# A change to a kernel

A Trainium2 kernel in raw Bass. Each change is traced through the code before it is run; then its result is given, and at the end why.

## The inputs

From the reference program:

~~~python
D_MODEL = 1024
BATCH = 1
SEQ = 256
DEPTH = 2
CTX_LEN = 256
GRID_W = 64
Q_BLOCK = 128
ROPE_THETA = 10000.0
EPS = 1e-6
F_GROUPS = 4
F_GROUP_DIM = 128
F_WIDTH = F_GROUPS * F_GROUP_DIM
MLA_HEADS = 8
MLA_Q_RANK = 256
MLA_KV_RANK = 256
MLA_NOPE_DIM = 64
MLA_ROPE_DIM = 32
MLA_QK_DIM = MLA_NOPE_DIM + MLA_ROPE_DIM
MLA_V_DIM = 64
MLA_WIDTH = MLA_HEADS * MLA_V_DIM
GQA_HEADS = 8
GQA_KV_HEADS = 2
GQA_GROUP = GQA_HEADS // GQA_KV_HEADS
GQA_HEAD_DIM = 64
GQA_WIDTH = GQA_HEADS * GQA_HEAD_DIM
GQA_KV_WIDTH = GQA_KV_HEADS * GQA_HEAD_DIM
N_BRANCHES = 3
D_FF = 4 * D_MODEL
N_MOD = 6
KV_COLS = MLA_KV_RANK + MLA_ROPE_DIM + 2 * GQA_KV_WIDTH
KV_SPLITS = (MLA_KV_RANK, MLA_KV_RANK + MLA_ROPE_DIM, MLA_KV_RANK + MLA_ROPE_DIM + GQA_KV_WIDTH)
REST_SPLITS = (F_WIDTH, F_WIDTH + MLA_Q_RANK, F_WIDTH + MLA_Q_RANK + GQA_WIDTH)
IN_COLS = KV_COLS + F_WIDTH + MLA_Q_RANK + GQA_WIDTH + N_BRANCHES * D_MODEL
D_FF_2 = 2816
NSA_HEADS = 8
NSA_GROUPS = 2
NSA_DH = 64
def setup_inputs(seed=0):
    out = dict(first_inputs(seed))
    for name, value in second_inputs(seed + 1).items():
        if name != "x":
            out[name + "_2"] = value
    return out
def setup_inputs(seed=0):
    import zlib
    import numpy as np
    out = dict(_drawn_inputs(seed))
    spreads = {}
    factors = {'ctx': 6.179,
     'b_ada': 4.541,
     'b_gate': 8.0,
     'mla_q_g': 8.0,
     'mla_kv_g': 8.0,
     'w_uq': 5.197,
     'w_uk': 5.846,
     'gqa_q_g': 8.0,
     'gqa_k_g': 8.0,
     'cmp_pos_k_2': 4.296,
     'gla_a_b_2': 2.969}
    for name, (base, spread) in spreads.items():
        noise = np.random.default_rng([zlib.crc32(name.encode()), seed]).standard_normal(out[name].shape)
        drawn = base * np.exp(spread * noise) if base else spread * noise
        out[name] = __import__('jax').numpy.asarray(drawn.astype(out[name].dtype))
    for name, factor in factors.items():
        out[name] = (out[name] * factor).astype(out[name].dtype)
    return out
~~~

## The kernel

This version passes the check below. Parts that the changes do not touch are left out, as marked.

~~~python
from contextlib import ExitStack, contextmanager
import concourse.bass as bass
from concourse import mybir
F32 = mybir.dt.float32
F32R = mybir.dt.float32r
ALU = mybir.AluOpType
ACT = mybir.ActivationFunctionType
AX = mybir.AxisListType.X
P = 128
D = 1024
KD = D // P
CTX, SEQ = 256, 256
TOK = CTX + SEQ
# ... lines 14 to 18 left out
HEADS, NOPE, ROPE, HD = 8, 64, 32, 64
# ... lines 20 to 28 left out
GH, DV, CHUNK = 4, 256, 64
# ... lines 30 to 34 left out
ADA_FIRST = 8
# ... lines 36 to 63 left out
def shape_constants():
# ... lines 65 to 69 left out
    c["pair"] = (i[:, None] // HD == i[None, :] // HD).astype(np.float64)
    def rotation(n):
        r = np.zeros((P, P))
        for m in range(P):
            half = n // 2
            if m % n < half:
                r[m + half, m] = -1.0
            else:
                r[m - half, m] = 1.0
        return r
    c["rot32"], c["rot64"] = rotation(ROPE), rotation(HD)
# ... lines 81 to 88 left out
    rows = np.repeat(np.arange(SEQ // grid_w), grid_w).astype(np.float32)
    cols = np.tile(np.arange(grid_w), SEQ // grid_w).astype(np.float32)
    for d_rot in (ROPE, HD):
        n = d_rot // 4
        freqs = np.float32(10000.0) ** (-np.arange(n, dtype=np.float32) / np.float32(n))
        a = np.concatenate([rows[:, None] * freqs, cols[:, None] * freqs], axis=-1).astype(np.float32)
# ... lines 95 to 100 left out
    c["eps64"] = np.full((P, 1), HD * EPS)
# ... lines 102 to 122 left out
            hot[k] = b == k
        return hot
    toeplitz = one_hot(255 - np.arange(512))
# ... lines 126 to 133 stand in the diff
        self.count = {}
        self.regs = []
        self.bank = 0
# ... lines 137 to 144 left out
    def next(self, name, n=1):
        self.count[name] = self.count.get(name, 0) + n
        return self.value(name)
    def take(self):
        b = self.bank
        self.bank = (b + 1) % BANKS
        return b, self.next(f"bank{b}")
    def again(self, b):
        return b, self.next(f"bank{b}")
    def last(self):
        b = (self.bank - 1) % BANKS
        return b, self.value(f"bank{b}")
    def panel(self):
        n = self.next("panel")
        assert self.kind() == "d"
# ... lines 160 to 162 left out
    def whole_panel(self):
        n = self.next("panel")
        assert self.kind() == "a"
        slot = (self.count["panel"] - 1) % SLOTS
        return slot, self.value("panel", SLOTS - 1, SLOTS), n
    def kind(self, ahead=0):
        j = self.count.get("panel", 0) - 1 + ahead
        return RING[j] if j < PANELS_1 else "d"
# ... lines 171 to 181 left out
        before = dict(self.count)
# ... lines 183 to 190 left out
class Chip:
    def __init__(self, nc, ctx):
# ... lines 193 to 211 left out
        at = 2 * KD * SEQ
# ... lines 213 to 232 left out
        self.ps = ctx.enter_context(nc.psum_tensor("ps", [P, BANKS, 512], F32))
# ... lines 234 to 237 left out
        self.bank_done = [sem(f"bank_done{b}") for b in range(BANKS)]
        self.bank_read = [sem(f"bank_read{b}") for b in range(BANKS)]
        self.sem = {name: sem(name) for name in (
# ... lines 241 to 244 left out
            "mods_ready", "squared_qk", "normed", "latent_rounded", "rstd_ready", "roped", "row_max", "prob_ready",
# ... lines 246 to 251 left out
    def area(self, at, *dims, rounded=False):
        n = 1
        for d in dims:
            n *= d
        v = (self.arena_r if rounded else self.arena)[:, at:at + n]
        if len(dims) == 1:
            return v
        names = "abcd"[:len(dims)]
        return v.rearrange(f"p ({' '.join(names)}) -> p {' '.join(names)}", **dict(zip(names[1:], dims[1:])))
    def split(self, hi, lo, *dims):
        return self.area(hi, *dims, rounded=True), self.area(lo, *dims, rounded=True)
    def moved(self, result):
        return self.bank_read[result[0]], result[1]
    def col(self, name):
        at, n = CONST[name]
        return self.const[:, at:at + n]
    def vec(self, name, j):
        t, r, _ = VEC[name]
# ... lines 270 to 279 left out
def cut(v, *at):
    return v[0][at], v[1][at]
ALL = slice(None)
# ... lines 283 to 289 stand in the diff
SQ, MEAN, STD, PLAIN = 0, 4096, 4608, 5120
HID, HID_HI, HID_SLOTS = 0, 4 * KD * TOK, 4
A2, A2_HI, SILU2, PLAIN2, SQ2, STD2 = 0, 5632, 11264, 12288, 16400, 18448
# ... lines 293 to 300 left out
XN, VN, TABLE, HOT, HOTC, BIAS_ROW = 0, 4096, 9216, 9344, 9856, VM
BIAS_TAKE = 14
SH1, SC1, G1, SH2, SC2, G2 = (KD * j for j in range(6))
HALVES = [(0, CTX), (CTX, TOK)]
N_VEC = len(VEC) + 2
PER_BANK = {f"bank{b}": 31 for b in range(BANKS)}
PER_LAYER = {**PER_BANK, "panel": PANELS_2, "squared": 3 * KD, "h_ready": 4 * KD, "act2_split": FT, "small_in": 48, "blocks_split": 2,
             "cmp_prob": 1, "nsa_prob": HEADS, "ob_squared": KD, "oa_split": 1, "ob_split": 2, "merged": 4}
# ... lines 309 to 326 stand in the diff
        S, ps, area = k.sem, k.ps, k.area
        ident, ones, pair = k.col("ident"), k.col("ones"), k.col("pair")
        block = ctx.enter_context(nc.Block())
        kr, kg = area(KR, TOK), area(KG, TOK)
        vg, fin = area(VG, 4, P), area(FIN, 4, TOK)
# ... lines 332 to 338 stand in the diff
        ckv_split, cq_split = k.split(CKV_HI, CKV_LO, 2, TOK), k.split(CQ_HI, CQ_LO, 2, TOK)
        rstd_kv, rstd_cq = k.rstd[:, 0:4], k.rstd[:, 4:8]
# ... lines 341 to 346 left out
        branch_split = [k.split(hi, lo, 4, TOK) for hi, lo in ((FIN_HI, FIN), (OM_HI, OM), (OG_HI, OG))]
# ... lines 348 to 352 left out
        kcmp, vcmp, hidk = area(KCMP, NCMP), area(VCMP, 2, HD), area(HIDK, 2, 2 * NCMP)
# ... lines 354 to 361 left out
        at = CONST["cos32"][0]
# ... lines 363 to 365 left out
        at = CONST["pair"][0]
# ... lines 367 to 378 left out
        def modulated(sc, sh, halves):
            return lambda kt: [(slice(*HALVES[s]), k.mods[:, sc + kt, s:s + 1], k.mods[:, sh + kt, s:s + 1])
# ... lines 381 to 392 left out
        def _(sp):
# ... lines 394 to 399 left out
            def load(s, parts):
                for j, (dst, src) in enumerate(parts):
# ... lines 402 to 404 left out
            def at(s, off, rows, cols):
                return k.ring[s][:, off:off + rows * cols].rearrange("p (k n) -> p k n", k=rows)
            def rows(w, r0=0, n=None):
# ... lines 408 to 421 left out
            for name, (t, r, n) in VEC.items():
# ... lines 423 to 425 left out
                if name in ("gqa_q_g", "gqa_k_g"):
                    for half in range(2):
                        sp.dma_start(vn[r:r + n, t, half * HD:(half + 1) * HD], src).then_inc(S["vec_in"], 16)
# ... lines 429 to 438 left out
            def modulations(first, n):
                for j in range(first, first + n):
                    ada(j // (MODS // 2), j % (MODS // 2) * 256)
            def project(l):
                w_in = rows(W["w_in"][l:l + 1])
# ... lines 444 to 457 left out
                for c in (0, 2):
                    s = slot()
                    v = at(s, 0, KD, 256)
                    load(s, [(v[:, :, j * P + a * HD:j * P + a * HD + HD],
                              w_in[:, :, 1312 + (4 * a + c + j) * HD:1312 + (4 * a + c + j + 1) * HD])
# ... lines 463 to 465 left out
                load(s, [(at(s, 0, 2, 512), rows(W["w_uk"][l:l + 1])), (at(s, 1024, 2, 512), rows(W["w_uv"][l:l + 1]))])
# ... lines 467 to 470 left out
                load(s, [(at(s, 1536, 2, 256), rows(W["w_uk"][l:l + 1])[:, :, 0:256])] + [(uqn[:, t], uq[:, t, :, 0:NOPE]) for t in range(2)]
# ... lines 472 to 479 left out
            def mix_and_mlp(l):
                lay = slice(l, l + 1)
                w_in = rows(W["w_in"][lay])
                go = W["w_go"][lay].rearrange("o (a c d) n -> a d (o c) n", a=2, d=HD)
# ... lines 484 to 488 left out
                def out_of(name, n):
                    s = slot()
                    v = at(s, 0, 4, 512)
                    load(s, [(v[HD * a:HD * a + HD], go[a][:, :, n:n + 512]) for a in range(2)]
                         if name == "w_go" else [(v, rows(W[name][lay])[:, :, n:n + 512])])
# ... lines 494 to 503 stand in the diff
                        out_of(name, n)
                for j in range(4):
                    s = slot()
                    load(s, [(at(s, 0, KD, 256), rows(W["w_o"][lay])[:, :, 256 * j:256 * j + 256])])
                feature_rows("ln1", l)
                with sp.Fori(0, 4) as i, T.loop(i, 4, {"panel": 4}):
                    for j in range(4):
                        s = slot()
                        load(s, [(at(s, 0, KD, 256), rows(W["w1"][lay])[:, :, bass.ds(i * 1024 + j * 256, 256)])])
                with sp.Fori(0, 4) as i, T.loop(i, 4, {"panel": 4}):
                    for j in range(4):
                        s = slot()
                        load(s, [(at(s, 0, 2, D), rows(W["w2"][lay])[:, bass.ds(i * 8 + 2 * j, 2), :])])
                feature_rows("ln2", l)
            def ffn(l, f):
                lay = bass.ds(l, 1)
                gate, up, down = (rows(W[f"{f}_w_{x}_2"][lay]) for x in ("gate", "up", "down"))
# ... lines 521 to 531 left out
            def second_mixer(l):
                lay = bass.ds(l, 1)
                w_in = rows(W["w_in_2"][lay])
# ... lines 535 to 538 left out
                for c in (0, 2):
                    s = slot()
                    v = at(s, 0, KD, 256)
                    load(s, [(v[:, :, j * P + a * HD:j * P + a * HD + HD],
                              w_in[:, :, (4 * a + c + j) * HD:(4 * a + c + j + 1) * HD])
                             for j in range(2) for a in range(2)])
                for g in (0, 2):
                    s = slot()
                    v = at(s, 0, KD, 256)
                    load(s, [(v[:, :, j * P + r * HD:j * P + r * HD + HD],
                              w_in[:, :, 512 + (g + j) * HD:512 + (g + j + 1) * HD]) for j in range(2) for r in range(2)])
# ... lines 550 to 553 left out
                for x in range(2):
                    sp.dma_start(w_cmp[x], rows(W[f"cmp_{'kv'[x]}_w2_2"][lay])).then_inc(S["small_in"], 16)
                for j in range(4):
                    cols(1304 + 256 * j, 256)
                    s = slot()
                    load(s, [(at(s, 0, 8, 256), rows(W[f"cmp_{'kv'[j // 2]}_w1_2"][lay])[:, 8 * (j % 2):8 * (j % 2) + 8, :])])
# ... lines 560 to 563 left out
                nsa = W["w_branch_nsa_2"][lay].rearrange("o (a c d) n -> a d (o c) n", a=2, d=HD)
                for n in (0, 512):
                    s = slot()
                    v = at(s, 0, 4, 512)
                    load(s, [(v[HD * a:HD * a + HD], nsa[a][:, :, n:n + 512]) for a in range(2)])
                cols(4392 + D + 768, 256)
                for name in ("w_branch_gla_2", "w_out_2"):
                    for j in range(4):
                        s = slot()
                        load(s, [(at(s, 0, KD, 256), rows(W[name][lay])[:, :, 256 * j:256 * j + 256])])
            for j in range(SLOTS, ADA_FIRST):
# ... lines 575 to 593 left out
        def _(pe):
            T = Tally()
            def bank():
                b, n = T.take()
                if not (isinstance(n, int) and n == 1):
                    pe.wait_ge(k.bank_read[b], n - 1)
                return b
# ... lines 601 to 608 left out
            def products(o, pairs, start=True, stop=True):
                passes = []
                for a, b in pairs:
                    passes += [(a[0], b[0]), (a[0], b[1]), (a[1], b[0])] if isinstance(a, tuple) else [(a, b)]
                for j, (lhsT, rhs) in enumerate(passes):
                    mm = pe.matmul(o, lhsT, rhs, start=start and j == 0, stop=stop and j == len(passes) - 1,
                                   skip_group_check=True)
                    if fresh[0]:
                        mm.then_inc(k.panel_begun, 1)
                        fresh[0] = False
                return mm
# ... lines 620 to 644 left out
            def flip(o, src):
                return pe.transpose(o, src, ident)
# ... lines 647 to 716 left out
            def coefficients(cols, sums, scratch, tiles):
# ... lines 718 to 731 left out
                turned = T.last()
# ... lines 733 to 743 left out
                pe.wait_ge(*k.moved(turned))
# ... lines 745 to 780 left out
            def modulate():
                before, ada["rows"] = ada["rows"], modulation()
                if before:
                    mods_turned(before, ada["group"] - 1)
                ada["group"] += 1
            def modulated_last():
                mods_turned(ada["rows"], ada["group"] - 1)
                ada["rows"] = None
# ... lines 789 to 823 left out
            def sums(cols):
# ... lines 825 to 829 left out
                for t in range(4):
                    at = slice(t * P, t * P + P)
                    mm = products(ps[:, b, t:t + 1], [(sq_ckv[:, j, at], ones[:, 0:1]) for j in range(2)])
                    if at.start >= cols.start:
                        products(ps[:, b, 4 + t:5 + t], [(sq_cq[:, j, at], ones[:, 0:1]) for j in range(2)])
                        for c in range(4):
                            o = 8 + 8 * t + 2 * c
                            mm = products(ps[:, b, o:o + 2], [(sq_qg[:, c, at], pair[:, 0:P:HD])])
# ... lines 838 to 860 left out
            def attention(l, cols):
                todo = units(l)
                n = cols.stop - cols.start
                pv = first = None
                turned = {}
                def dense(tiles):
                    w = view(panel(), 0, KD, 256)
# ... lines 868 to 876 stand in the diff
                        c0 = HALVES[half][0] + q * P
                        qs = slice(c0, c0 + P)
                        bs = [bank() for _ in range(2)]
                        for a in range(2):
                            at = slice(HD * a, HD * a + HD)
                            x, y = (qn[at, c, qs], kn[at, c, keys]) if kind == "m" else (qg[at, c, qs], kg[at, keys])
                            mm = products(ps[:, bs[a], 0:keys.stop], [(x, y)], stop=kind == "g")
                            if kind == "g":
                                mm.then_inc(k.bank_done[bs[a]], 1)
                        if kind == "m":
                            for a in range(2):
                                r0 = HD * a + ROPE * (c % 2)
# ... lines 889 to 911 stand in the diff
                        pe.wait_ge(*k.moved(first))
                        result(SEQ, [(dft1[:, t, 0:P], cos_s[:, t, :]) for t in range(2)]
                               + [(dft1[:, t, P:2 * P], nsin_s[:, t, :]) for t in range(2)])
                        first = None
                    if u in dft_steps(l):
                        half, g = dft_steps(l)[u]
# ... lines 918 to 920 left out
                        for t in range(2):
                            c0 = HALVES[half][0] + t * P
                            mm = products(ps[:, b, t * 2 * P:(t + 1) * 2 * P], [(fin[:, g, c0:c0 + P], dft_d)])
                        mm.then_inc(k.bank_done[b], 1)
                        first = T.last()
                    if u in OPENED[l]:
                        dense(2)
                    if u in FOURIER[l]:
                        w = view(panel(), 0, 4, 512)
                        if u == min(FOURIER[l]):
# ... lines 931 to 945 stand in the diff
                    for g in range(1, 3):
                        for j in range(2):
# ... lines 948 to 981 left out
            def mlp(l, cols, behind):
# ... lines 983 to 1010 left out
                for m in range(KD):
                    for j in range(2):
# ... lines 1013 to 1016 left out
                        elif m == KD - 1:
# ... lines 1018 to 1124 left out
            def in_projections():
# ... lines 1126 to 1168 left out
                turned = T.last()
# ... lines 1170 to 1183 left out
                pe.wait_ge(*k.moved(turned))
# ... lines 1185 to 1194 left out
            def sparse_attention(compressed):
# ... lines 1196 to 1204 left out
                pv, turned = None, {}
                for u in range(HEADS + 2):
# ... lines 1207 to 1240 left out
                    if u >= 2:
                        c, q = (u - 2) // 2, u % 2
                        if q == 0:
                            pv = bank()
                        pe.wait_ge(*k.moved(turned[u - 2]))
# ... lines 1246 to 1256 left out
                        if q == 1:
                            mm.then_inc(k.bank_done[pv], 1)
            def linear_attention(keys_in):
# ... lines 1260 to 1273 left out
                for n in range(NCH - 1):
                    rows = slice(CHUNK * (n % 2), CHUNK * (n % 2) + CHUNK)
                    for hp in range(2):
                        b = bank()
                        for j in range(2):
                            h = 2 * hp + j
                            mm = products(ps[:, b, j * DV:j * DV + DV],
                                          [(kst[rows, n // 2, h, :], vb[rows, n // 2, h * DV:h * DV + DV])])
# ... lines 1282 to 1306 left out
            def merge():
# ... lines 1308 to 1313 left out
                for x_split, sem, tiles in ((ob_split, "ob_split", 4), (mixed2_split, "merged", 2)):
                    for j in range(4):
                        w = view(panel(), 0, KD, 256)
                        bs = [bank() for _ in range(2)]
                        if sem == "merged" and j == 3:
                            for m, b in enumerate(bs):
# ... lines 1320 to 1337 left out
            for kt in range(KD):
                pe.wait_ge(S["final_ready"], T.next("final_ready"))
                for t in range(2):
                    at = slice(t * P, t * P + P)
                    mm = flip(ps[:, bs[2 * (kt // 4) + t], kt % 4 * P:kt % 4 * P + P], plain2[:, kt, at])
# ... lines 1343 to 1349 left out
        def _(pool):
            T = Tally()
            def low():
                s, _, _ = T.panel()
                pool.wait_ge(k.hi_ready[s], T.split_rounds(s))
                for c0 in range(0, SLOT, SLOT // 4):
# ... lines 1356 to 1362 stand in the diff
                    low()
            rest = PANELS_1 + LAYERS * PANELS_2 - T.count["panel"]
# ... lines 1365 to 1369 left out
        def _(act):
            T = Tally()
            def skip(n):
                for _ in range(n):
                    T.take()
                return T.last()
            eps, one = k.col("eps"), k.col("one")
            def split():
                while T.kind(1) == "a":
                    T.whole_panel()
                s, rounds, _ = T.panel()
                act.wait_ge(k.panel_landed[s], rounds * LAND)
                act.activation(k.ring_hi[s][:, :], k.ring[s][:, :], ACT.Copy).then_inc(k.hi_ready[s], 1)
            act.wait_ge(*k.moved(skip(1)))
            act.wait_ge(S["silu_zero"], T.next("silu_zero"))
            for s, name in enumerate(("c_ctx", "c")):
# ... lines 1386 to 1389 left out
            def modulation(group):
                b, v = T.take()
                act.wait_ge(k.bank_done[b], v)
                act.activation(k.mod_rows[group % 2], ps[:, b, :], ACT.Copy).then_inc(k.bank_read[b], 1)
            def first_norm(centred, affine):
# ... lines 1395 to 1398 left out
                modulate()
# ... lines 1400 to 1402 left out
                modulate()
                skip(2)
                modulate()
                modulate()
                modulated_last()
# ... lines 1408 to 1411 left out
            def modulate_tokens(plain, cols, affine, last=None):
                for kt in range(KD):
# ... lines 1414 to 1422 left out
                    act.activation(k.h[0][:, kt, cols], plain[:, kt, cols], ACT.Copy).then_inc(S["h_rounded"], 1)
# ... lines 1424 to 1434 left out
            def coefficients(cols, sums, scratch, tiles):
# ... lines 1436 to 1439 left out
                act.activation(scratch.strips[:, 0:n], ps[:, b, 0:n], ACT.Copy).then_inc(k.bank_read[b], 1)
                skip(1)
                turned = T.take()
# ... lines 1443 to 1452 left out
                act.activation(k.token_rows[0:nr, 0:n], ps[0:nr, b, 0:n], ACT.Copy).then_inc(k.bank_read[b], 1)
                b, v = ends
                act.wait_ge(k.bank_done[b], v)
                act.activation(token_ends[0:33, 0:n], ps[0:33, b, 0:n], ACT.Copy).then_inc(k.bank_read[b], 1)
# ... lines 1457 to 1461 left out
            def modulate():
                modulation(ada["group"])
                ada["group"] += 1
                if ada["turn"]:
                    skip(1)
                ada["turn"] = True
            def modulated_last():
                skip(1)
                ada["turn"] = False
            def project(l, cols, behind=None):
# ... lines 1472 to 1490 left out
                for x, (b, v) in zip((kr, kg), tiles[2:4]):
# ... lines 1492 to 1494 left out
                    act.activation(x, ps[:, b, 0:TOK], ACT.Copy).then_inc(k.bank_read[b], 1)
# ... lines 1496 to 1511 left out
                act.activation(vg, ps[:, b, :].rearrange("p (t c) -> p t c", t=4),
                               ACT.Copy).then_inc(k.bank_read[b], 1)
                b, v = T.take()
                act.wait_ge(k.bank_done[b], v)
                act.activation(fin[:, 0, cols], ps[:, b, 0:n], ACT.Copy).then_inc(k.bank_read[b], 1)
            def sums(cols):
                for o, w in ((std_kv, RANK), (std_kg, HD)):
# ... lines 1519 to 1528 left out
            def heads(cols):
# ... lines 1530 to 1533 left out
                for t in range(4):
                    b, v = T.take()
                    act.wait_ge(k.bank_done[b], v)
                    act.activation(vm[:, t, :], ps[:, b, 0:512], ACT.Identity, scale=rstd_kv[:, t:t + 1]).then_inc(k.bank_read[b], 1)
                split()
                for o in [qn[:, c, cols] for c in range(4)] + [qr[:, j, cols] for j in range(2)]:
                    b, v = T.take()
                    act.wait_ge(k.bank_done[b], v)
                    act.activation(o, ps[:, b, 0:n], ACT.Copy).then_inc(k.bank_read[b], 1)
                skip(len(rotated))
            def attention(l, cols):
                todo = units(l)
# ... lines 1546 to 1548 left out
                def fin_tiles(ms):
                    for m in ms:
                        b, v = T.take()
# ... lines 1552 to 1560 stand in the diff
                        n = HALVES[half][1]
                        tt = 2 * half + q
                        tiles = [T.take() for _ in range(2)]
# ... lines 1564 to 1579 stand in the diff
                    if second is not None:
                        half, g = second
                        b, v = T.take()
                        act.wait_ge(k.bank_done[b], v)
                        act.activation(fin[:, g, slice(*HALVES[half])], ps[:, b, 0:SEQ],
                                       ACT.Copy).then_inc(k.bank_read[b], 1)
# ... lines 1586 to 1590 left out
                    if u in OPENED[l]:
# ... lines 1592 to 1599 left out
                    if 0 <= u - ROUND[l] < 4:
                        g = u - ROUND[l]
                        act.activation(branch_split[0][0][:, g, cols], fin[:, g, cols], ACT.Copy) \
# ... lines 1603 to 1616 stand in the diff
                act.wait_ge(*k.moved(attended))
                for x, x_split in zip(branch[1:], branch_split[1:]):
                    act.activation(x_split[0][:, :, cols], x[:, :, cols], ACT.Copy).then_inc(S["branch_rounded"], 1)
# ... lines 1620 to 1635 left out
            def mixed_half(c, cols):
                act.wait_ge(S["gated"], T.next("gated", 4))
                for j in range(2 * c, 2 * c + 2):
                    two = slice(2 * j, 2 * j + 2)
                    act.activation(mixed_split[0][:, two, cols], mixed[:, two, cols], ACT.Copy) \
# ... lines 1641 to 1657 left out
            def mlp(l, cols, behind):
# ... lines 1659 to 1681 left out
                def rounded(kt):
                    act.activation(hid_hi[:, kt % HID_SLOTS, :], hid[:, kt, :], ACT.Copy).then_inc(S["hid_rounded"], 1)
# ... lines 1684 to 1748 left out
            def ffn(panels_after):
                def pair(j, two, first=False):
# ... lines 1751 to 1760 left out
                    act.activation(act2_split[0][:, two, :], act2[:, two, :], ACT.Copy).then_inc(S["act2_rounded"], 1)
# ... lines 1762 to 1769 left out
            def in_projections():
# ... lines 1771 to 1774 left out
                for kt in range(KD):
                    act.wait_ge(S["h_plain"], T.next("h_plain"))
                    act.activation(k.h2[0][:, kt, :], plain2[:, kt, :], ACT.Copy).then_inc(S["h_rounded"], 1)
# ... lines 1778 to 1785 left out
                act.activation(area(ALR, SEQ)[0:16, :], ps[0:16, b, 0:SEQ], ACT.Copy).then_inc(k.bank_read[b], 1)
# ... lines 1787 to 1791 left out
                for key, value in ((kslc, vslc), (kwin, vwin)):
# ... lines 1793 to 1795 left out
                    act.activation(key, ps[:, b, 0:SEQ], ACT.Copy).then_inc(k.bank_read[b], 1)
                    b, v = T.take()
                    act.wait_ge(k.bank_done[b], v)
                    act.activation(value, two(b), ACT.Copy).then_inc(k.bank_read[b], 1)
                act.wait_ge(S["minus_abs_z"], T.next("minus_abs_z"))
                act.activation(t1, t1, ACT.Exp).then_inc(S["act_step"], 1)
# ... lines 1802 to 1809 left out
                act.activation(kin, t1, ACT.Exp, scale=-1.0 / TAU).then_inc(S["edecay"], 1)
# ... lines 1811 to 1814 left out
                act.activation(tail, tail, ACT.Exp, scale=1.0 / TAU).then_inc(S["edecay"], 1)
# ... lines 1816 to 1827 left out
                def values(c):
# ... lines 1829 to 1831 left out
                    act.activation(vb[:, :, c * 256:c * 256 + 256], ps[:, b, :].rearrange("p (t c) -> p t c", t=2),
                                   ACT.Copy).then_inc(k.bank_read[b], 1)
# ... lines 1834 to 1846 left out
                act.activation(vcmp, ps[:, b, HD:3 * HD].rearrange("p (g c) -> p g c", g=2),
                               ACT.Copy).then_inc(k.bank_read[b], 1)
                values(2)
                values(3)
            def plain_tiles(dst):
                for o in dst:
                    b, v = T.take()
                    act.wait_ge(k.bank_done[b], v)
                    act.activation(o, ps[:, b, 0:SEQ], ACT.Copy).then_inc(k.bank_read[b], 1)
# ... lines 1856 to 1861 left out
            def sparse_attention():
# ... lines 1863 to 1865 left out
                act.activation(pc, pc, ACT.Exp).then_inc(S["cmp_exp"], 1)
                for u in range(HEADS + 2):
# ... lines 1868 to 1881 left out
                    if 1 <= u <= HEADS:
                        q = (u - 1) % 2
                        n = 2 * (q + 1)
                        for a in range(2):
                            b, v = T.take()
                            act.wait_ge(k.bank_done[b], v)
                            act.activation(probT2[q][:, a], ps[:, b, 0:n * P].rearrange("p (t c) -> p t c", t=n),
                                           ACT.Copy).then_inc(k.bank_read[b], 1)
                    if u == 2:
                        b, v = T.take()
                        act.wait_ge(k.bank_done[b], v)
                        act.activation(pcT, ps[:, b, :].rearrange("p (t c) -> p t c", t=4),
                                       ACT.Copy).then_inc(k.bank_read[b], 1)
                    if u >= 2 and u % 2 == 0:
                        attended = skip(1)
                return attended
            def linear_attention(attended):
                for t in range(2):
                    b, v = T.take()
                    act.wait_ge(k.bank_done[b], v)
                    act.activation(kst[:, t], ps[:, b, :].rearrange("p (t c) -> p t c", t=4),
                                   ACT.Copy).then_inc(k.bank_read[b], 1)
# ... lines 1904 to 1910 left out
                act.wait_ge(*k.moved(attended))
                act.activation(oa_split[0], oa, ACT.Copy).then_inc(S["oa_rounded"], 1)
# ... lines 1913 to 1923 left out
            def merge(l):
# ... lines 1925 to 1927 left out
                for hp in range(2):
                    four = slice(4 * hp, 4 * hp + 4)
                    act.wait_ge(S["ob_ready"], T.next("ob_ready"))
                    act.activation(ob_split[0][:, four, :], ob[:, four, :], ACT.Copy).then_inc(S["ob_rounded"], 1)
                sigmoid_tiles(6)
                for j in range(4):
# ... lines 1934 to 1937 left out
                    act.activation(mixed2_split[0][:, two, :], gate1[:, two, :], ACT.Copy).then_inc(S["merged_rounded"], 1)
# ... lines 1939 to 1960 left out
        def _(dve):
            T = Tally()
            def skip(n):
                for _ in range(n):
                    T.take()
                return T.last()
# ... lines 1967 to 1994 left out
            def modulate(rows=True):
                if rows:
                    skip(1)
                if ada["turn"]:
                    ada["done"].append((ada["group"] - 1, *T.take()))
                ada["turn"] = rows
                ada["group"] += rows
            def modulations():
                for group, b, v in ada["done"]:
                    modulation(group, b, v)
                ada["done"] = []
# ... lines 2006 to 2173 left out
            def sums(l):
                kv, kg_sum, rows = (T.take() for _ in range(3))
                dve.wait_ge(*k.moved(kv))
                dve.reciprocal(std_kv, std_kv)
                dve.wait_ge(*k.moved(rows))
# ... lines 2179 to 2189 left out
            def rope():
                todo = rotated
                for j, (name, x) in enumerate(todo):
# ... lines 2193 to 2195 left out
                    dve.tensor_tensor(area(ROT + j * SEQ, SEQ), ps[:, b, 0:SEQ], sin, ALU.mult) \
# ... lines 2197 to 2200 left out
                for j, (name, x) in enumerate(todo):
                    ins = dve.tensor_tensor(x[:, CTX:TOK], x[:, CTX:TOK], area(ROT + j * SEQ, SEQ), ALU.add)
                ins.then_inc(S["roped"], 1)
            def attention(l, cols):
                todo = units(l)
                n_cols = cols.stop - cols.start
                score, opened = {}, []
                out_of = None
                second = False
                def moved(u):
                    kind, half, c, q = todo[u]
                    b, n = out_of
                    dve.wait_ge(k.bank_done[b], n)
                    o = om if kind == "m" else og
                    dve.tensor_copy(o[:, c, slice(*HALVES[half])], ps[:, b, 0:SEQ]).then_inc(k.bank_read[b], 1)
                def maxima(u):
                    kind, half, c, q = todo[u]
                    buf, n, tt = u % 2, HALVES[half][1], 2 * half + q
                    nmax = k.stat[:, 8 * buf:8 * buf + 2]
                    score[u] = [T.take() for _ in range(2)]
                    for a, (b, v) in enumerate(score[u]):
# ... lines 2222 to 2225 left out
                    rstd = over(rstd_cq[:, tt:tt + 1], [P, 2]) if kind == "m" else rstd_qg[:, tt, c, :]
                    dve.tensor_tensor(nmax, nmax, rstd, ALU.mult).then_inc(S["row_max"], 1)
                def probabilities(u):
                    buf, n = u % 2, HALVES[todo[u][1]][1]
                    dve.wait_ge(*k.moved(score[u][1]))
                    rsum = k.stat[:, 8 * buf + 2:8 * buf + 4]
# ... lines 2232 to 2255 stand in the diff
                    if second:
                        skip(1)
                        second = False
# ... lines 2259 to 2263 left out
                    if u in OPENED[l]:
# ... lines 2265 to 2271 left out
                    if u in FOURIER[l]:
                        for m in range(4):
                            m += 4 * (u == FOURIER[l][1])
                            dve.wait_ge(*k.moved(opened[m]))
                            b, v = T.take()
# ... lines 2277 to 2284 stand in the diff
                if l == 0:
                    x = k.xT[:, :, cols]
                    dve.tensor_scalar(x, x, ALPHA, None, ALU.mult)
# ... lines 2288 to 2315 left out
            def residual(tile, b, cols, halves, g):
                for s in halves:
                    c0, c1 = HALVES[s]
# ... lines 2319 to 2553 left out
            def sparse_attention():
# ... lines 2555 to 2581 left out
                out_of = {}
                def moved(u):
                    b, n = out_of[u // 2]
                    dve.wait_ge(k.bank_done[b], n)
                    return dve.tensor_copy(oa[:, u // 2, :], ps[:, b, 0:SEQ]).then_inc(k.bank_read[b], 1)
# ... lines 2587 to 2739 left out
~~~

## The check

Each version is built for the chip and then run in the instruction-level simulator with its race detector on. The run must end, and the outputs must be finite and agree with the reference within bounds. A version can fail by a data race, a semaphore race, a deadlock, NaN or inf, wrong values, a read of memory that it has not written, or a refusal by the build. The simulator fills memory that was never written with NaN and refuses most reads of bytes that still belong to an earlier tile.

## Change 1, to the kernel above

~~~diff
--- before.py
+++ after.py
@@ -126,8 +126,8 @@
     blocks = one_hot(s[None, :] - (np.arange(NCMP)[:, None] * CMP_STRIDE + CMP_BLOCK - 1))
     return {"consts": consts, "minus_ones": -np.ones((1, D), np.float32), "bucket_of_distance": toeplitz,
             "bucket_of_block": np.ascontiguousarray(blocks.reshape(BUCKETS + 1, NCMP * SEQ))}
-RING = "a" * ADA_FIRST + "d" * 10 + "a" * 16 + "dddd" + "a" * 8 + "d" + "a" * 4 + "d" * 49 \
-    + "d" * 10 + "a" * 8 + "dddd" + "aadaa" + "d" * 49
+RING = "a" * ADA_FIRST + "d" * 10 + "a" * 16 + "dddd" + "a" * 12 + "d" * 50 \
+    + "d" * 10 + "a" * 8 + "dddd" + "a" * 4 + "d" * 50
 assert len(RING) == PANELS_1 and RING.count("a") == ADA
 class Tally:
     def __init__(self):
@@ -283,7 +283,7 @@
 ARENA = 19456
 CKV_HI, CKV_LO, CQ_HI, CQ_LO, VG, KG, QG, DFT1, KR, QR, QN, KN, FIN, OM, VM = (
     0, 1024, 2048, 3072, 4096, 4608, 5120, 7168, 7680, 8192, 9216, 11264, 13312, 15360, 17408)
-PROB, PROBT, ROT, OG = 0, 3072, 0, VM
+PROB, PROBT, ROT, OG = 0, 2048, 0, VM
 SQ_CKV, SQ_CQ, SQ_QG, SQ_KG, STD_KV, STD_KG = OM, OM + 1024, VM, FIN + 1536, FIN + 512, FIN + 1024
 FIN_HI, OM_HI, OG_HI, MIXED, TMP_M, GATES = DFT1, 0, 2048, QN, VG, FIN
 MIXED_HI = 0
@@ -309,18 +309,17 @@
 def units(l):
     return [(kind, half, c, q) for kind in "mg" for half in ((0, 1) if l == 0 else (1,)) for c in range(HEADS // 2)
             for q in range(2)]
-LAG_T, LAG_PV = 2, 3
-GROUPS = (1, 3, 4, 6, 8, 10, 12, 13, 20, 21, 23, 25, 29, 31), (1, 2, 4, 6, 11, 13)
+LAG = 2
+GROUPS, LAST = ((1, 2, 4, 6, 8, 10, 11, 12, 19, 20, 22, 24, 26, 28), (1, 2, 4, 6, 11, 13)), (30, 14)
 OPENED = (15, 16, 17, 18), (7, 8, 9, 10)
-FOURIER = (26, 32), (12, 16)
+FOURIER = (32, 33), (16, 17)
 ROUND = 16, 8
-AHEAD = (13, 14, 15, 16, 24, 30, 31, 32), (5, 7, 8, 9, 10, 13, 15, 16)
+AHEAD = (13, 14, 15, 16, 28, 30, 32, 33), (5, 7, 8, 9, 13, 15, 16, 17)
 def dft_steps(l):
     todo = [(half, g) for half in ((0, 1) if l == 0 else (1,)) for g in range(4)]
-    first = 4 if l == 0 else 2
-    return {first + j: u for j, u in enumerate(todo)}
+    return {2 + j: u for j, u in enumerate(todo)}
 def pv_opens(u, todo):
-    return u >= LAG_PV and todo[u - LAG_PV][3] == 0
+    return LAG <= u < len(todo) + LAG and todo[u - LAG][3] == 0
 def build(nc, W, out, scratch, copies):
     with ExitStack() as ctx:
         k = Chip(nc, ctx)
@@ -332,7 +331,7 @@
         qg, qn, qr = area(QG, 4, TOK), area(QN, 4, TOK), area(QR, 2, TOK)
         kn, vm = area(KN, 4, TOK), area(VM, 4, TOK)
         om, og = area(OM, 4, TOK), area(OG, 4, TOK)
-        prob, probT = area(PROB, 3, 2, TOK), area(PROBT, 4, SEQ)
+        prob, probT = area(PROB, 2, 2, TOK), area(PROBT, 4, SEQ)
         dft1 = area(DFT1, 2, 2 * P)
         sq_ckv, sq_cq, sq_qg, sq_kg = area(SQ_CKV, 2, TOK), area(SQ_CQ, 2, TOK), area(SQ_QG, 4, TOK), area(SQ_KG, TOK)
         std_kv, std_kg = area(STD_KV, TOK), area(STD_KG, TOK)
@@ -494,10 +493,9 @@
                 modulations(*((8, 16) if l == 0 else (36, 8)))
                 for n in (0, 512):
                     gates(0, n)
-                modulations(*((24, 8) if l == 0 else (44, 2)))
-                out_of("w_fo", 0)
-                modulations(*((32, 4) if l == 0 else (46, 2)))
-                out_of("w_fo", 512)
+                modulations(*((24, 12) if l == 0 else (44, 4)))
+                for n in (0, 512):
+                    out_of("w_fo", n)
                 for n in (0, 512):
                     for g, name in ((1, "w_mo"), (2, "w_go")):
                         gates(g, n)
@@ -868,9 +866,16 @@
                     return two_results(n, [tile(w, m, k.h, cols) for m in range(tiles)])
                 dense(2)
                 pe.wait_ge(S["roped"], T.next("roped"))
-                for u in range(len(todo) + LAG_PV):
-                    if u == len(todo) + LAG_PV - 1:
-                        modulated_last()
+                for u in range(len(todo) + LAG):
+                    if LAG <= u < len(todo) + LAG:
+                        _, half, _, _ = todo[u - LAG]
+                        pe.wait_ge(S["prob_ready"], T.next("prob_ready"))
+                        for a in range(2):
+                            b = bank()
+                            for t in range(HALVES[half][1] // P):
+                                mm = flip(ps[:, b, t * P:t * P + P], prob[:, (u - LAG) % 2, a, t * P:t * P + P])
+                            mm.then_inc(k.bank_done[b], 1)
+                        turned[u - LAG] = T.last()
                     if u < len(todo):
                         kind, half, c, q = todo[u]
                         keys = slice(0, HALVES[half][1])
@@ -889,23 +894,10 @@
                                 rot = slice(r0, r0 + ROPE)
                                 products(ps[:, bs[a], 0:keys.stop], [(qr[rot, (2 * c + a) // 4, qs], kr[rot, keys])],
                                          start=False).then_inc(k.bank_done[bs[a]], 1)
-                    if u >= LAG_PV:
-                        kind, half, c, q = todo[u - LAG_PV]
-                        tt = HALVES[half][1] // P
-                        if pv_opens(u, todo):
-                            pv = bank()
-                        pe.wait_ge(*k.moved(turned[u - LAG_PV]))
-                        for t in range(tt):
-                            for a in range(2):
-                                at = slice(HD * a, HD * a + HD)
-                                h = 2 * c + a
-                                mm = products(ps[at, pv, q * P:q * P + P],
-                                              [(vm[:, t, h * HD:h * HD + HD] if kind == "m" else vg[:, t, at],
-                                                probT[:, t, a * P:a * P + P])], t == 0, t == tt - 1)
-                        if q == 1:
-                            mm.then_inc(k.bank_done[pv], 1)
                     if u in GROUPS[l]:
                         modulate()
+                    if u == LAST[l]:
+                        modulated_last()
                     if u == 0:
                         fin_in = dense(1)
                     if first:
@@ -931,15 +923,21 @@
                             pe.wait_ge(S["branch_split"], T.next("branch_split", 4))
                         for m in (0, 2):
                             two_results(n, [tile(w, m + j, branch_split[0], cols) for j in range(2)])
-                    if LAG_T <= u < len(todo) + LAG_T:
-                        _, half, _, _ = todo[u - LAG_T]
-                        pe.wait_ge(S["prob_ready"], T.next("prob_ready"))
-                        for a in range(2):
-                            b = bank()
-                            for t in range(HALVES[half][1] // P):
-                                mm = flip(ps[:, b, t * P:t * P + P], prob[:, (u - LAG_T) % 3, a, t * P:t * P + P])
-                            mm.then_inc(k.bank_done[b], 1)
-                        turned[u - LAG_T] = T.last()
+                    if u >= LAG:
+                        kind, half, c, q = todo[u - LAG]
+                        tt = HALVES[half][1] // P
+                        if pv_opens(u, todo):
+                            pv = bank()
+                        pe.wait_ge(*k.moved(turned[u - LAG]))
+                        for t in range(tt):
+                            for a in range(2):
+                                at = slice(HD * a, HD * a + HD)
+                                h = 2 * c + a
+                                mm = products(ps[at, pv, q * P:q * P + P],
+                                              [(vm[:, t, h * HD:h * HD + HD] if kind == "m" else vg[:, t, at],
+                                                probT[:, t, a * P:a * P + P])], t == 0, t == tt - 1)
+                        if q == 1:
+                            mm.then_inc(k.bank_done[pv], 1)
             def branches(l, cols):
                 n = cols.stop - cols.start
                 for c in range(2):
@@ -1356,7 +1354,7 @@
                     part = slice(c0, c0 + SLOT // 4)
                     ins = pool.tensor_tensor(k.ring_lo[s][:, part], k.ring[s][:, part], k.ring_hi[s][:, part], ALU.subtract)
                 ins.then_inc(k.lo_ready[s], 1)
-            for kind in RING[:RING.rindex("a") + 2]:
+            for kind in RING[:RING.rindex("a") + 3]:
                 if kind == "a":
                     T.whole_panel()
                 else:
@@ -1552,9 +1550,15 @@
                         act.wait_ge(k.bank_done[b], v)
                         act.activation(fin[:, m, cols], ps[:, b, 0:n_cols], ACT.Copy).then_inc(k.bank_read[b], 1)
                 fin_tiles((1, 2))
-                for u in range(len(todo) + LAG_PV):
-                    if u == len(todo) + LAG_PV - 1:
-                        modulated_last()
+                for u in range(len(todo) + LAG):
+                    if LAG <= u < len(todo) + LAG:
+                        tt = HALVES[todo[u - LAG][1]][1] // P
+                        for a in range(2):
+                            b, v = T.take()
+                            act.wait_ge(k.bank_done[b], v)
+                            act.activation(probT[:, 0:tt, a * P:a * P + P],
+                                           ps[:, b, 0:tt * P].rearrange("p (t c) -> p t c", t=tt),
+                                           ACT.Copy).then_inc(k.bank_read[b], 1)
                     if u < len(todo):
                         kind, half, c, q = todo[u]
                         buf = u % 2
@@ -1564,16 +1568,16 @@
                         act.wait_ge(S["row_max"], T.next("row_max"))
                         for a, (b, v) in enumerate(tiles):
                             act.wait_ge(k.bank_done[b], v)
-                            act.activation(prob[:, u % 3, a, 0:n], ps[:, b, 0:n], ACT.Exp,
+                            act.activation(prob[:, buf, a, 0:n], ps[:, b, 0:n], ACT.Exp,
                                            bias=k.stat[:, 8 * buf + a:8 * buf + a + 1],
                                            scale=rstd_cq[:, tt:tt + 1] if kind == "m" else rstd_qg[:, tt, c, a:a + 1],
                                            accum_out=k.stat[:, 8 * buf + 2 + a:8 * buf + 3 + a]) \
                                 .then_inc(k.bank_read[b], 1)
-                    if pv_opens(u, todo):
-                        attended = skip(1)
                     if u in GROUPS[l]:
                         modulate()
-                    if u in AHEAD[l]:
+                    if u == LAST[l]:
+                        modulated_last()
+                    if u in AHEAD[l] and u in OPENED[l]:
                         split()
                     if u == 0:
                         fin_tiles((3,))
@@ -1603,14 +1607,10 @@
                             .then_inc(S["branch_rounded"], 1)
                     if u in FOURIER[l]:
                         skip(4)
-                    if LAG_T <= u < len(todo) + LAG_T:
-                        tt = HALVES[todo[u - LAG_T][1]][1] // P
-                        for a in range(2):
-                            b, v = T.take()
-                            act.wait_ge(k.bank_done[b], v)
-                            act.activation(probT[:, 0:tt, a * P:a * P + P],
-                                           ps[:, b, 0:tt * P].rearrange("p (t c) -> p t c", t=tt),
-                                           ACT.Copy).then_inc(k.bank_read[b], 1)
+                    if u in AHEAD[l] and u not in OPENED[l]:
+                        split()
+                    if pv_opens(u, todo):
+                        attended = skip(1)
                 return attended
             def branches(l, cols, attended):
                 n = cols.stop - cols.start
@@ -2232,24 +2232,23 @@
                     dve.reciprocal(rsum, rsum).then_inc(S["dve_step"], 1)
                     dve.wait_ge(S["dve_step"], T.next("dve_step"))
                     for a in range(2):
-                        p = prob[:, u % 3, a, 0:n]
+                        p = prob[:, u % 2, a, 0:n]
                         ins = dve.tensor_scalar(p, p, rsum[:, a:a + 1], None, ALU.mult)
                     ins.then_inc(S["prob_ready"], 1)
                 skip(2)
-                for u in range(len(todo) + LAG_PV):
-                    if u == len(todo) + LAG_PV - 1:
-                        modulate(rows=False)
-                        modulations()
+                for u in range(len(todo) + LAG):
+                    if LAG <= u:
+                        skip(2)
+                    if u >= 4 and u % 2 == 0:
+                        moved(u - 3)
                     if u < len(todo):
                         maxima(u)
-                    if pv_opens(u, todo):
-                        out_of = T.take()
-                    elif u >= LAG_PV:
-                        moved(u - LAG_PV)
                     if 1 <= u <= len(todo):
                         probabilities(u - 1)
                     if u in GROUPS[l]:
                         modulate()
+                    if u == LAST[l]:
+                        modulate(rows=False)
                     modulations()
                     if u == 0:
                         skip(1)
@@ -2277,8 +2276,9 @@
                             dve.wait_ge(k.bank_done[b], v)
                             dve.tensor_tensor(mixed[:, m, cols], mixed[:, m, cols], ps[:, b, 0:n_cols], ALU.mult) \
                                 .then_inc(k.bank_read[b], 1)
-                    if LAG_T <= u < len(todo) + LAG_T:
-                        skip(2)
+                    if pv_opens(u, todo):
+                        out_of = T.take()
+                moved(len(todo) - 1)
                 scales((l * MODS + SC2,) + ((MODS + SC1,) if l == 0 else ()))
             def branches(l, cols):
                 n = cols.stop - cols.start
~~~

### Trace

1. Inventory.
- `RING`: the panel kinds are reordered near each layer's ada tail.
- `PROBT` moves from 3072 to 2048, and `prob` goes from three buffers to two.
- One `LAG = 2` replaces 2 and 3. `GROUPS`, `LAST`, `FOURIER`, `AHEAD`, `dft_steps` and `pv_opens` change.
- SP: one ada batch, then both `w_fo` panels.
- PE: the flips of u-2 move to the top of the step, PV to its end, and `modulated_last` to `LAST`.
- Pool: the slice bound goes from +2 to +3.
- ACT: probT copies move to the top, `u % 3` becomes `buf`, some `split()` calls move late, and the PV skip goes last.
- DVE: `skip(2)` is first, `moved(u - 3)` runs on even u, `out_of` is taken last, and one `moved` follows the loop.

2. Does `RING` keep its length and match SP? Old first tail: 8+1+4+49 = 62; new 12+50 = 62. Old second tail: 5+49 = 54; new 4+50 = 54. The ada count is 8+16+12+8+4 = 48, as before. SP issues 16 a, 4 gates, 12 a, two `w_fo` in layer 0, and 8 a, 4 gates, 4 a, two `w_fo` in layer 1. These match.

3. PE consumption, two panels per group. Layer 0: groups 1,2,4,6,8,10,11,12 use 16, then `OPENED` 15..18 uses 4 gates, groups 19,20,22,24,26,28 use 12, then `FOURIER` 32, 33. Layer 1: 1,2,4,6 use 8, gates at 7..10, 11 and 13 use 4, then 16, 17. The orders agree. Pool's prefix was total-49+1 and is now total-50+2, both total-48, so `rest` is unchanged.

4. Do all engines take banks in one order? PE: flips 2 (u>=2), scores 2, modulation 1 plus turned 1, `LAST` 1, dense(1) at u=0, DFT result, DFT first, gates 2, Fourier 4, PV 1. ACT: two takes for probT, two scores, `modulate`, `skip(1)` in `modulated_last`, `fin_tiles((3,))`, the DFT takes, opened, `skip(4)`, then `attended = skip(1)`. DVE: `skip(2)`, `maxima`, `modulate`, `modulate(rows=False)`, `skip(1)` at u=0, second, opened, four Fourier takes, `out_of = T.take()`. The printed parts agree; some middle DFT and gate lines are left out but their relative place is unchanged. DVE's `if LAG <= u: skip(2)` has no upper test, but u ends at len+1, where flips still exist.

5. `LAST` at 30 follows group 28 and 14 follows 13. DVE with `rows=False` takes the turned bank, leaves `group` alone, and the next line `modulations()` consumes it. The pairing is intact.

6. Is `out_of` correct when moved late? At u=2 DVE takes the bank for unit 0. PE finishes units 0 and 1 at ends of u=2 and u=3. At u=4, `moved(1)` runs before the new take at the end of u=4. The middle trip u=18 moves unit 15. At u=32, `moved(29)`, then the take for unit 30; after the loop `moved(31)`. Layer 1 moves 1..13 at u=4..16, then 15. Each pair is moved once.

7. Can PE wrap onto its own open PV bank? That bank is open from the end of an even step through the odd one, and `(b + 1) % BANKS` over eight banks permits at most seven takes between. u=3: flips 2, scores 2, DFT result 1, DFT first 1 = 6; likewise 5, 7, 9, none a group step. u=11: 2+2+2 = 6. u=17: 2+2+2 gates = 6. u=19: 6. u=33: 2+4 = 6. Layer 1: u=3, 5 give 6; 7, 9, 11, 13 give 6; 17 gives 6. None reaches eight.

8. A busy step is u=4: 2+2+2+1+1+1 = 9 takes, so its PV bank is the first flip bank of the same step. ACT reads that at the very top of its step 4, before needing anything later from PE. DVE's `moved(1)` needs PV(1), issued at PE step 3. No cycle appears.

9. Main dependency loop: flips(u-2) need `prob_ready` from `probabilities(u-2)` in DVE step u-1, behind `maxima(u-1)`, whose scores PE issued in step u-1. PV(u-2) needs ACT's copies at the top of step u. `maxima(u)` sits behind PV(u-3), at PE step u-1. Every edge points backwards.

10. Two `prob` buffers: exp(u) overwrites what flips(u-2) read. ACT waits `bank_done` for both flip banks before the exponentials, and PE issues flips before scores(u). The Trainium skill's TensorE page states that matmuls start and complete in program order. DVE's multiply of that buffer precedes `prob_ready`. Ordered.

11. Single `probT`: ACT writes unit u-2 after flips(u-2) are done; PE issued those after PV(u-3), the last reader. The same in-order completion closes it.

12. Overlays: `prob` spans 2*2*512 = 2048 words, 0..2048; `probT` 4*256 = 1024 words, 2048..3072, so no overlap and below `VG` at 4096. Region 2048..3072 was held by the third prob buffer. The first probT write, u=2, follows row maxima, which follow rope on DVE, and PE flips issued after the query products. Rounding into `OG_HI` at 2048 waits on `attended`, released only after PV(31) finished. `og` over `vm`: the first write is `moved(17)`, whose bank is done after PV(15), the last `vm` read.

13. DFT now starts at u=2 in layer 0; does `fin` exist? ACT fills tile 3 at u=0. The PE wait before the first DFT lies in left-out lines; layer 1 uses the same code at u=2. Results end at u=10, before `ROUND` 16 overwrites `DFT1`.

14. Splits: eight in each layer as before. Layer 0: 13,14,15,16 serve gates at 15..18, 28 serves 32, 30 serves 33, and 32, 33 serve what follows. Could `split()` wait for a slot freed only later? At ACT 28 the fo0 panel follows ada panels PE uses at 28, and the split comes after `modulate()`. At 33 the panel two before is fo1, consumed at PE 33 without ACT's later work. Layer 1's split at 5 precedes group 6; its slot comes free by u=4 if `SLOTS` is at least four. That value is left out, and the split only moved later within step 5. Splits 13, 15, 16, 17 serve 16, 17 and the next two panels, likewise without a cycle.

15. `FOURIER` reading: `branch_split` needs `ROUND` at 16..19, long before 32; DVE emits `probabilities(31)` before its Fourier takes, so PE's flips at 33 proceed.

16. Weighing: no fault found. The riskiest new access is exp(u) into `prob[:, buf]` with only two buffers, closed by ACT's wait on the flips' `bank_done` earlier in the step. Residual risk lies in left-out DFT and slot lines. The forecast is that the version should pass.

Verdict before the run: it passes the check (chance of passing: 88 in 100).

### Result

The version passed the check. It also gave the right result on a Trainium2 chip.

## Why change 1 passed

A near version deadlocked:

~~~text
DeadlockException: Deadlock detected!
simulate(): machine quiescent with 30 timeline(s) still parked — deadlock:
  core 0 I-14177: parked on SemWait { wait: SyncWait { sync_type: semaphore, id: 106, ant_name: Some("hi_ready2"), wait_mode: sem_ge_imm, wait_value: Some(3), wait_reg: None }, receive_overhead_ns: 35 }
  core 0 I-14753: parked on SemWait { wait: SyncWait { sync_type: semaphore, id: 114, ant_name: Some("bank_done1"), wait_mode: sem_ge_imm, wait_value: Some(11), wait_reg: None }, receive_overhead_ns: 8 }
[cut]
~~~

From that version to this one:

~~~diff
--- before.py
+++ after.py
@@ -2240,8 +2240,8 @@
                     if LAG <= u:
                         skip(2)
+                    if u >= 4 and u % 2 == 0:
+                        moved(u - 3)
                     if u < len(todo):
                         maxima(u)
-                    if u >= 4 and u % 2 == 0:
-                        moved(u - 3)
                     if 1 <= u <= len(todo):
                         probabilities(u - 1)
~~~

The tightest place is PE's reuse of a PV bank. `take` cycles through eight banks, and `bank` waits on `bank_read` before reuse. The PV bank opened at the end of an even step u-2 is freed only by DVE's `moved(u - 3)` at step u. PE takes at least four banks in step u-1 (two flips, two scores), then, while `u < len(todo)`, two flips and two scores in step u. The eighth take is the PV bank itself, so no later than the second score bank of step u, PE waits for that copy. At u=4 in layer 0, step 3 takes six, so the second flip already waits.

Here `moved(u - 3)` stands before `maxima(u)`. It needs only PV(u-3), issued at the end of PE step u-1, so it frees the bank.

The near version called `maxima(u)` first. DVE then waited for `bank_done` of scores PE could not finish, while PE waited for the `bank_read` behind that wait. The parked `bank_done1` wait for 11 fits a bank not produced. The wait on `hi_ready2` for 3 is likely Pool in `low`, held up behind ACT. The message names neither engine. The deciding rule comes from the code: the release must precede the wait on work that needs the bank.

The trace in hindsight. The forecast was right. Steps 7 and 9 come closest to the cause. Step 7 recounts correctly to six takes on the busy odd steps, but tests only reuse while PV is still open. Step 9 says "Every edge points backwards" and is true here, yet lists no edge from `moved(u - 3)` through `bank_read` to the flips or scores of step u. Step 8 says `moved(1)` needs PV(1), without saying that PE step 4 needs `moved(1)`. Step 16 names the `prob` buffers as the main risk instead. Step 13 rested on a left-out DFT wait and step 14 on the left-out `SLOTS`; step 4 left some middle takes open. The pass settles these doubts for the runs made.

To carry over. When a schedule change moves bank takes or drains in a ring of PSUM banks, count from each take to the take that reuses its bank, and check that the draining engine frees it before waiting on any result issued after that reuse.
